# A change to a kernel

A Trainium2 kernel in Tile for eight cores. Each change is traced through the code before it is run; then its result is given, and at the end why.

## The inputs

From the reference program:

~~~python
D_MODEL = 1024
BATCH = 1
SEQ = 128
DEPTH = 2
DEC_BATCH = 1
DEC_SEQ = 512
PAST_LEN = 128
GRID_W = 64
MIX_WIDTH = D_MODEL
A_WIDTH = MIX_WIDTH // 2
A_HEADS = 4
A_DV = A_WIDTH // A_HEADS
A_DK = A_DV
QK = A_HEADS * A_DK
CONV_K = 3
DELTA_CHUNK = 64
B_WIDTH = MIX_WIDTH // 4
B_GROUPS = 4
B_GC = B_WIDTH // B_GROUPS
SGU_CHUNK = 128
C_WIDTH = MIX_WIDTH - A_WIDTH - B_WIDTH
POOL_WINDOWS = (2, 4, 8, 16)
C_GC = C_WIDTH // len(POOL_WINDOWS)
IN_SPLITS = (QK, QK, A_WIDTH, A_WIDTH, 2 * A_HEADS, 2 * A_HEADS, B_WIDTH, B_WIDTH, C_WIDTH)
IN_COLS = sum(IN_SPLITS)
FF_HIDDEN = ((8 * D_MODEL // 3 + 255) // 256) * 256
N_MOD = 6
EPS = 1e-6
kernel_name = 'hybrid_delta_sgu_pool_dit_step'
_first_inputs = setup_float32
_narrow_inputs = setup_float32
~~~

The reference program's inputs, by name, type and shape, before any split over the cores:

~~~text
x_prompt: bfloat16 [1, 128, 1024]
x_sample: bfloat16 [1, 512, 1024]
state_delta: bfloat16 [1, 2, 2, 4, 128, 128]
c: bfloat16 [1, 1024]
c_ctx: bfloat16 [1024]
w_in: bfloat16 [2, 1024, 2832]
conv_w: bfloat16 [2, 3, 1536]
a_log: bfloat16 [2, 2, 4]
dt_bias: bfloat16 [2, 2, 4]
delta_norm_g: bfloat16 [2, 128]
sgu_norm_g: bfloat16 [2, 256]
w_spatial: bfloat16 [2, 4, 128, 128]
b_spatial: bfloat16 [2, 4, 128]
w_pool: bfloat16 [2, 4, 64, 64]
pool_scale: bfloat16 [2, 256]
w_out: bfloat16 [2, 1024, 1024]
norm1_g: bfloat16 [2, 1024]
norm2_g: bfloat16 [2, 1024]
w_mod: bfloat16 [2, 1024, 6144]
b_mod: bfloat16 [2, 6144]
w_gu: bfloat16 [2, 1024, 5632]
w_down: bfloat16 [2, 2816, 1024]
norm_f: bfloat16 [1024]
~~~

## The kernel

This version passes the check below. Parts that the changes do not touch are left out, as marked.

~~~python
import numpy as np
import ml_dtypes
from concourse import mybir, bass
BF = mybir.dt.bfloat16
F32 = mybir.dt.float32
AF = mybir.ActivationFunctionType
ALU = mybir.AluOpType
AX = mybir.AxisListType
GRP = [list(range(8))]
EPS = 1e-6
NEG = -30000.0
QE = 0.128
NSLAB = 10
NMID = 6
NWARM = 8
def input_shard_spec():
    a8 = ("core_a", "core_b", "hbm")
    hd = ("core_a", "core_b")
    return {
        "x_prompt": (None, a8, None),
        "x_sample": (None, a8, None),
        "state_delta": (None, None, "hbm", hd, None, None),
        "w_down": (None, a8, None),
        "w_spatial": (None, hd, None, None),
        "b_spatial": (None, hd, None),
        "w_pool": (None, hd, None, "hbm"),
        "norm1_g": (None, a8),
        "norm2_g": (None, a8),
        "pool_scale": (None, a8),
        "sgu_norm_g": (None, a8),
        "a_log": (None, "hbm", hd),
        "dt_bias": (None, "hbm", hd),
    }
# ... lines 34 to 61 left out
def kernel(tc, ins, outs):
    nc = tc.nc
    V, A, G, T, SP = nc.vector, nc.scalar, nc.gpsimd, nc.tensor, nc.sync
# ... lines 65 to 77 left out
    with ExitStack() as es:
        P = es.enter_context(tc.sbuf_pool(name="persist", bufs=1))
        W2 = es.enter_context(tc.sbuf_pool(name="work", bufs=2))
        W1 = es.enter_context(tc.sbuf_pool(name="work1", bufs=1))
        WM = es.enter_context(tc.sbuf_pool(name="wmods", bufs=NSLAB))
        PB = es.enter_context(tc.psum_pool(name="pbig", bufs=2))
        PS = es.enter_context(tc.psum_pool(name="psm", bufs=4))
        def big(nm):
            return PB.tile([128, 1024], F32, name=nm, tag="big")
        def sm(nm):
            return PS.tile([128, 512], F32, name=nm, tag="sm")
        def pt(shape, dt, nm, tag=None):
            return P.tile(shape, dt, name=nm, tag=tag or nm)
        def regs(eng):
            p = eng.partition_id()
            return eng.snap(p), eng.snap(p // 2), eng.snap(p % 2)
# ... lines 94 to 100 left out
        I = Iw[:]
# ... lines 102 to 105 left out
        def nml(l):
            return cd[:, 384 + (l - 1) * 64:384 + l * 64]
# ... lines 108 to 114 left out
        wi = pt([128, 8, 688], BF, "wi", "wi")
# ... lines 116 to 120 left out
        chain_ = [None]
        def act(*a, **kw):
            return chained(lambda: A.activation(*a, **kw))
        def chained(f):
            if chain_[0] is None:
                i = f()
            else:
                with tc.issue_after(chain_[0]):
                    i = f()
            chain_[0] = i.ins
            return i
        def expset():
            chained(lambda: A.preload_act_table_set("natural_log_exp_and_others"))
        def siluset():
            chained(lambda: A.preload_act_table_set("silu_and_others"))
        SP.dma_start(out=stA[0:8, :], in_=ins["c"][0].rearrange("(a b) -> a b", b=128))
        SP.dma_start(out=stA[8:16, :], in_=ins["c_ctx"][:].rearrange("(a b) -> a b", b=128))
        A.dma_start(out=Iw[:], in_=id_d[:, :])
        A.dma_start(out=xl[0:64, :], in_=ins["x_sample"][0])
        A.dma_start(out=xl[64:80, :], in_=ins["x_prompt"][0])
        A.dma_start(out=pec[:], in_=col_d[:, :])
        def load_mod(l, j, gate=None):
            dst = WM.tile([128, 8, 128], BF, name="wmod", tag="wmod")
            if gate is not None:
                gate(dst[:, 0, 0:1])
            wv = ins["w_mod"][l].rearrange("(k p) (j n) -> j p k n", p=128, n=1024)
            SP.dma_start(out=dst[:], in_=wv[j][:, :, ds(pid * 128, 128)])
            return dst
        bmv = ins["b_mod"][:, :].rearrange("l (j b p) -> (l j) b p", b=8, p=128)
        SP.dma_start(out=stA[16:28, :], in_=bmv[:, ds(pid, 1), :].rearrange("a b p -> a (b p)"))
        G.dma_start(out=stA[28:30, :], in_=ins["norm1_g"][:, :])
        G.dma_start(out=stA[30:32, :], in_=ins["norm2_g"][:, :])
# ... lines 153 to 160 left out
        JJ = pt([128, 2, 128], BF, "JJ")
        G.dma_start(out=cd[:], in_=cdir_d[:, :])
        G.dma_start(out=adt[:, 0:2], in_=ins["a_log"][:, :, :].flatten().partition_broadcast(128))
        G.dma_start(out=adt[:, 2:4], in_=ins["dt_bias"][:, :, :].flatten().partition_broadcast(128))
        G.dma_start(out=stB[0:8, :], in_=ins["norm_f"][:].rearrange("(a b) -> a b", b=128))
        G.dma_start(out=stB[26:28, :], in_=ins["delta_norm_g"][:, :])
        G.dma_start(out=stB[28:30, 32:64], in_=ins["pool_scale"][:, :])
        G.dma_start(out=stB[28:30, 96:128], in_=ins["pool_scale"][:, :])
        G.dma_start(out=stB[30:32, :], in_=ins["b_spatial"][:, 0, :])
# ... lines 170 to 175 left out
        def wi_load(w, l, which):
            wv = ins["w_in"][l].rearrange("(k p) n -> p k n", p=128)
            cols = {
                "g": [(512, 16, 2048)],
                "q": [(0, 128, hh * 128)],
                "k": [(128, 128, 512 + hh * 128)],
                "v": [(256, 128, 1024 + hh * 128)],
                "z": [(384, 128, 1536 + hh * 128)],
                "t": [(528, 32, 2320 + pid * 32), (560, 32, 2320 + oth * 32), (592, 32, 2064 + pid * 32), (624, 64, 2576 + hh * 64)],
            }[which]
            for o, n, c in cols:
                SP.dma_start(out=w[:, :, o:o + n], in_=wv[:, :, c:c + n] if isinstance(c, int) else wv[:, :, ds(c, n)])
# ... lines 188 to 191 left out
        SP.dma_start(out=poolm[:], in_=pool_d[ds(hh, 1), :, :].rearrange("a p n -> (a p) n"))
        def xchg(o, i, **kw):
            xchgs([(o, i)], **kw)
        def xchgs(pairs, **kw):
            with tc.collective(replica_groups=GRP, shared_outs=[o for o, _ in pairs], sems=1) as cc:
                (recv,) = cc.sems
                inc = 0
                for o, i in pairs:
                    inc += cc.remote_dma_broadcast_einops(o, i, remote_sem=recv, **kw)
                cc.wait_inc(recv, inc, acquire=[o for o, _ in pairs])
        def xchgs_each(items):
            with tc.collective(replica_groups=GRP, shared_outs=[o for o, _, _ in items], sems=len(items)) as cc:
                incs = [cc.remote_dma_broadcast_einops(o, i, remote_sem=cc.sems[n], **kw) for n, (o, i, kw) in enumerate(items)]
                for n, (o, _, _) in enumerate(items):
                    cc.wait_inc(cc.sems[n], incs[n], acquire=[o])
        def pair(nm):
            return big(nm)
        def blk(ps, f):
            o = (f // 4) * 512 + (f % 4) * 80
            return ps[:, o:o + 80]
        def half(ps, h_):
            return ps[:, h_ * 512:h_ * 512 + 320].rearrange("p (f n) -> p f n", n=80)
        pst = sm("pst")
# ... lines 215 to 220 left out
        xf = pt([128, 8, 80], F32, "xf")
# ... lines 222 to 227 left out
        A.copy(xf[:, 4:8, 64:80], half(px, 1)[:, :, 64:80])
        def modmm(ps, o, w):
            for k in range(8):
                T.matmul(ps[:, o:o + 2], lhsT=w[:, k, :], rhs=cs[:, k, :], start=(k == 0), stop=(k == 7))
        pm = sm("pm0")
# ... lines 233 to 245 left out
        MA = pt([128, 8, 4], F32, "MA")
        xchg(MA[:], ma[:].rearrange("p a b -> p (a b)"), repeat="R p f -> S p R f")
        def full(src, nm, pool=None):
            t = (pool or W1).tile([128, 8, 80], F32, name=nm, tag=nm)
            G.tensor_copy(t[:, :, 0:64], src[:, :, 0:1].to_broadcast([128, 8, 64]))
            G.tensor_copy(t[:, :, 64:80], src[:, :, 1:2].to_broadcast([128, 8, 16]))
            return t
        def rstd(nm):
            sq = W1.tile([128, 8, 80], BF, name="sqx", tag="sqx")
            pss = sm("pss")
            for h_ in range(2):
                A.activation(sq[:, h_ * 4:h_ * 4 + 4, :], xf[:, h_ * 4:h_ * 4 + 4, :], AF.Square)
            for f in range(8):
                lastpe[0] = T.matmul(pss[:, 0:80], lhsT=ones[:], rhs=sq[:, f, :], start=(f == 0), stop=(f == 7)).ins
            r = W2.tile([128, 80], F32, name="r" + nm, tag="r")
            act(r[:], pss[:, 0:80], AF.Ln, bias=epc[:, 0:1], scale=1.0 / 1024)
            act(r[:], r[:], AF.Exp, scale=-0.5)
            return r
        def r8k(tl):
            return tl[:].rearrange("p k (r n) -> p k r n", r=8)
        def xs(XA_, k):
            return XA_[k // 4][0][:, k % 4, :]
        def xp(XA_, k):
            return XA_[k // 4][1][:, k % 4, :]
        def h_tiles():
            return [(W2.tile([128, 4, 64], BF, name=f"hs{i}", tag=f"hs{i}"), W2.tile([128, 4, 16], BF, name=f"hp{i}", tag=f"hp{i}")) for i in range(2)]
        def send(nm, hh_):
            XA = [(pt([128, 4, 512], BF, f"XS{i}{nm}", f"XS{i}"), pt([128, 4, 128], BF, f"XP{i}{nm}", f"XP{i}")) for i in range(2)]
            aps = [[t[:] for t in x] for x in XA]
            with tc.collective(replica_groups=GRP, shared_outs=aps[0] + aps[1], sems=2) as cc:
                incs = []
                for i in range(2):
                    incs.append(sum(cc.remote_dma_broadcast_einops(r8k(XA[i][j]), hh_[i][j][:], remote_sem=cc.sems[i], repeat="R p k f -> S p k R f") for j in range(2)))
                for i in range(2):
                    cc.wait_inc(cc.sems[i], incs[i], acquire=aps[i])
            warm(hh_[1][0])
            return XA
        def warm(dep):
            pwm = sm("pwm")
            with tc.issue_after(lastpe[0]):
                for _ in range(NWARM):
                    T.matmul(pwm[:], lhsT=dep[:].rearrange("p k n -> p (k n)")[:, 0:128], rhs=zer[:], start=True, stop=True)
        lastpe = [None]
        zer = pt([128, 512], BF, "zer")
        V.memset(zer[:], 0.0)
        def send_h(nm, afull, sfull):
            r = rstd(nm)
            xa = W1.tile([128, 8, 80], F32, name="xa", tag="xa")
            V.tensor_tensor(xa[:], xf[:], afull[:], ALU.mult)
            hh_ = h_tiles()
            for i in range(2):
                k_ = slice(i * 4, i * 4 + 4)
                V.tensor_tensor(xa[:, k_], xa[:, k_], r[:].unsqueeze(1).to_broadcast([128, 4, 80]), ALU.mult)
                V.tensor_tensor(hh_[i][0][:], xa[:, k_, 0:64], sfull[:, k_, 0:64], ALU.add)
                V.tensor_tensor(hh_[i][1][:], xa[:, k_, 64:80], sfull[:, k_, 64:80], ALU.add)
            return send(nm, hh_)
        def add_x(gf, srcs, base=None):
            tmp = W1.tile([128, 8, 80], F32, name="xtmp", tag="xtmp")
            for h_ in range(2):
                s_ = slice(h_ * 4, h_ * 4 + 4)
                V.tensor_tensor(tmp[:, s_, :], srcs[h_], gf[:, s_, :], ALU.mult)
                V.tensor_tensor(xf[:, s_, :], (base or xf)[:, s_, :], tmp[:, s_, :], ALU.add)
        def r8(ap):
            return ap.rearrange("p (r n) -> p r n", r=8)
        def proj(ps, w, c0, c1, XA_, ks=range(8)):
            n = c1 - c0
            for k in ks:
                T.matmul(ps[0:n, 0:512], lhsT=w[:, k, c0:c1], rhs=xs(XA_, k), start=(k == 0), stop=(k == 7))
                T.matmul(ps[0:n, 512:640], lhsT=w[:, k, c0:c1], rhs=xp(XA_, k), start=(k == 0), stop=(k == 7))
        Hn = [pt([128, 5, 128], BF, f"H{l}") for l in range(1, 7)]
        for l in range(6):
            V.memset(Hn[l][:], 0.0)
        epz = pt([128, 8, 2, 80], BF, "epz")
        ep1 = pt([128, 8, 80], BF, "ep1")
        ysd = pt([128, 5, 128], BF, "ysd")
        V.memset(ysd[:], 0.0)
        stp = pt([128, 2, 128], BF, "stp")
        r = rstd("a0")
        xr = W1.tile([128, 8, 80], F32, name="xa", tag="xa")
        V.tensor_tensor(xr[:], xf[:], r[:].unsqueeze(1).to_broadcast([128, 8, 80]), ALU.mult)
        hh_ = h_tiles()
        for i in range(2):
            k_ = slice(i * 4, i * 4 + 4)
            for s_, n0, n1 in ((0, 0, 64), (1, 64, 80)):
                n = n1 - n0
                E = V if s_ == 0 else G
                E.tensor_tensor(xr[:, k_, n0:n1], xr[:, k_, n0:n1], MA[:, k_, s_:s_ + 1].to_broadcast([128, 4, n]), ALU.mult)
                hlast = E.tensor_tensor(hh_[i][s_][:], xr[:, k_, n0:n1], MA[:, k_, 2 + s_:3 + s_].to_broadcast([128, 4, n]), ALU.add)
                if s_ == 0:
                    hs_last = hlast
        pst2 = sm("pst2")
# ... lines 337 to 353 left out
        def diags(l):
            with tc.issue_after(hs_last.ins):
                for c in (1, 0, 2):
                    for t in range(3):
                        V.tensor_scalar(dg[:, l * 9 + c * 3 + t, :], I, tap[:, c * 2 + l, t:t + 1], None, ALU.mult)
        def gate_w(l, w):
            g_ = pt([128, 8, 2], BF, f"gw{l}", "gw")
            v_ = w[:, :, 512:528].rearrange("p k (g i) -> p k g i", i=8)[:, :, :, ds(gi, 1)].rearrange("p k g i -> p k (g i)")
            for c, m in ((0, -1.0), (1, 1.0)):
                V.tensor_scalar(g_[:, :, c], v_[:, :, c], m, None, ALU.mult)
            return g_
        gw = gate_w(0, wi)
# ... lines 366 to 369 left out
        XA = send("a0", hh_)
        diags(0)
        gate = pt([128, 1], BF, "gate")
        G.tensor_copy(gate[:], XA[1][1][:, 0, 0:1])
        def after(dst):
            G.tensor_copy(dst, gate[0:dst.shape[0], :])
        for o in (256, 384, 528, 560, 592, 624):
# ... lines 377 to 380 left out
        G.dma_start(out=sng[:], in_=ins["sgu_norm_g"][:, :].flatten().partition_broadcast(128))
        G.dma_start(out=wsp[:], in_=ins["w_spatial"][:, 0].rearrange("l t s -> t l s"))
        G.dma_start(out=wpl[:], in_=ins["w_pool"][:, 0].rearrange("l c d -> c l d"))
        G.dma_start(out=s0[:], in_=ins["state_delta"][0, :, 0, 0].rearrange("l k e -> k l e"))
        def load_wo(l):
            wov = ins["w_out"][l]
            a_ = pt([128, 4, 1024], BF, f"woA{l}", "woA")
            b_ = pt([128, 4, 1024], BF, f"woB{l}", "woB")
            after(a_[:, 0, 0:1])
            after(b_[:, 0, 0:1])
            for d_ in range(2):
                for i_, r0 in enumerate((512, 768)):
                    o_ = d_ * 64 + i_ * 32
                    SP.dma_start(out=b_[o_:o_ + 32], in_=wov[r0:r0 + 256, :].rearrange("(h d p) n -> d p h n", d=2, p=32)[d_])
            SP.dma_start(out=a_[:], in_=wov[0:512, :].rearrange("(r p) n -> p r n", p=128))
            return a_, b_
        def load_gu(l):
            gv = ins["w_gu"][l].rearrange("(k p) n -> p k n", p=128)
            g_ = pt([128, 8, 704], BF, f"wg{l}", "wg")
            after(g_[:, 0, 0:1])
            after(g_[:, 0, 352:353])
            SP.dma_start(out=g_[:, :, 0:352], in_=gv[:, :, ds(pid * 352, 352)])
            SP.dma_start(out=g_[:, :, 352:704], in_=gv[:, :, ds(2816 + pid * 352, 352)])
            return g_
        def load_down(l):
            d_ = pt([128, 3, 1024], BF, f"wd{l}", "wd")
            after(d_[:, 0, 0:1])
            after(d_[0:96, 2, 0:1])
            SP.dma_start(out=d_[:, 0:2, :], in_=ins["w_down"][l][0:256, :].rearrange("(k p) n -> p k n", p=128))
            SP.dma_start(out=d_[0:96, 2, :], in_=ins["w_down"][l][256:352, :])
            return d_
        def late_consts():
            diags(1)
            sgh = pt([128, 64], F32, "sgh")
            V.tensor_scalar(sgh[:], sng[:], 0.5, None, ALU.mult)
            bsh = pt([128, 2], F32, "bsh")
            V.tensor_scalar(bsh[:], pv[:, 30:32], 0.5, None, ALU.mult)
            pws = sm("pws")
            for l in range(2):
                T.matmul(pws[:, l * 128:(l + 1) * 128], lhsT=wsp[:, l, :], rhs=I, start=True, stop=True)
            wsT = pt([128, 2, 128], BF, "wsT")
            V.tensor_copy(wsT[:], pws[:, 0:256].rearrange("p (l n) -> p l n", l=2))
            wp2 = pt([64, 2, 128], BF, "wp2")
            V.memset(wp2[:], 0.0)
            for d_ in range(2):
                V.tensor_scalar(wp2[:, :, d_ * 64 + 32:d_ * 64 + 64], wpl[:], dm[0:64, d_:d_ + 1], None, ALU.mult)
            return sgh, bsh, wsT, wp2
        LATE = [(0, j) for j in range(2, 6)] + [(1, j) for j in range(6)]
        slabs = [load_mod(l_, j, after) for l_, j in LATE[:4]]
        wo = load_wo(0)
        wgd = [load_gu(0), None]
        mhalf = pt([128, 5], F32, "mhalf")
        V.memset(mhalf[:], -0.5)
        GR = ((0, 3), (3, 5))
        a2a = dict(rearrange="R p S f -> S p R f")
        gather = dict(repeat="R p f -> S p R f")
        def mods(l, pm, o):
            modmm(pm, o * 2, slabs[l * 4 + o])
        def mods_out(l, pm):
            n, b0 = (4, 0) if l == 0 else (6, 4)
            m = pt([128, n, 2], F32, f"ml{l}")
            V.tensor_tensor(m[:], pm[:, 0:2 * n].rearrange("p (a s) -> p a s", s=2), mb_[:, b0:b0 + n].unsqueeze(2).to_broadcast([128, n, 2]), ALU.add)
            V.tensor_tensor(m[:], m[:], mg_[:, b0:b0 + n].unsqueeze(2).to_broadcast([128, n, 2]), ALU.mult)
            ML_ = pt([128, 8, 2 * n], F32, f"ML{l}")
            return ML_[:], m[:].rearrange("p a b -> p (a b)"), gather
        def mixer(l, w, gw, XA_):
            with tc.manual_schedule(engines={mybir.EngineType.PE, mybir.EngineType.Activation, mybir.EngineType.DVE}):
                return mixer_body(l, w, gw, XA_)
        def mixer_body(l, w, gw, XA_):
            sgh, bsh, wsT, wp2 = late
            def u5(ap):
                return ap.rearrange("p (u n) -> p u n", n=128)
            qts = {}
            def sel_a(c, ps, parts=(0, 1)):
                if c not in qts:
                    qts[c] = W2.tile([128, 640], BF, name="qt", tag="qt")
                for i in parts:
                    o, n = ((0, 512), (512, 128))[i]
                    A.activation(qts[c][:, o:o + n], ps[:, o:o + n], AF.Identity, scale=dm[:, 0:1])
            def sel_v(c, ps, parts=(0, 1)):
                for i in parts:
                    if i == 0:
                        V.scalar_tensor_tensor(qf[c][:, 1:513], ps[:, 511::-1], dm[:, 1:2], qts[c][:, 0:512], ALU.mult, ALU.add)
                    else:
                        V.scalar_tensor_tensor(qf[c][:, 515:643], ps[:, 639:511:-1], dm[:, 1:2], qts[c][:, 512:640], ALU.mult, ALU.add)
            def conv_feat(c, pc, tps=range(3)):
                for tp_ in tps:
                    D = dg[:, l * 9 + c * 3 + tp_, :]
                    T.matmul(pc[:, 0:512], lhsT=D, rhs=qf[c][:, tp_:tp_ + 512], start=(tp_ == 0), stop=(tp_ == 2))
                    T.matmul(pc[:, 512:640], lhsT=D, rhs=qf[c][:, 514 + tp_:514 + tp_ + 128], start=(tp_ == 0), stop=(tp_ == 2))
            def conv_tok(c, pc, t):
                o = t * 128 if t < 4 else 514
                for tp_ in range(3):
                    T.matmul(pc[:, t * 128:(t + 1) * 128], lhsT=qf[c][:, o + tp_:o + tp_ + 128], rhs=dg[:, l * 9 + c * 3 + tp_, :],
                             start=(tp_ == 0), stop=(tp_ == 2))
            def pj(ps, c, k0, k1):
                proj(ps, w, c * 128, c * 128 + 128, XA_, range(k0, k1))
            def lhx(t, k):
                return xs(XA_, k)[:, t * 128:(t + 1) * 128] if t < 4 else xp(XA_, k)
            tm = pt([128, 5, 160], F32, "tm")
            xz = pt([128, 8, 320], BF, "xz", "dp0")
            for i in range(2):
                V.tensor_copy(xz[:, i * 4:i * 4 + 4, 0:256], XA_[i][0][:, :, ds(vhf * 256, 256)])
                V.tensor_copy(xz[:, i * 4:i * 4 + 4, 256:320], XA_[i][1][:, :, ds(vhf * 64, 64)])
            psk = big("psk")
            pj(psk, 1, 0, 8)
# ... lines 487 to 490 left out
            for t in range(5):
                for k in range(8):
                    T.matmul(pgt[:, t * 2:t * 2 + 2], lhsT=lhx(t, k), rhs=gw[:, k, :], start=(k == 0), stop=(k == 7))
            gt = W2.tile([128, 2, 5], F32, name="gt", tag="gt")
            V.tensor_tensor(gt[:], pgt[:, 0:10].rearrange("p (t g) -> p g t", g=2), dtb[:, l, :].unsqueeze(2).to_broadcast([128, 2, 5]), ALU.add)
            ab = W2.tile([128, 2, 5], F32, name="ab", tag="ab")
            V.scalar_tensor_tensor(ab[:], gt[:], -1.0, gt[:], ALU.mult, ALU.max)
            sel_v(1, psk, (1,))
            act(ab[:], ab[:], AF.Exp, scale=-1.0)
            act(ab[:], ab[:], AF.Ln, bias=1.0)
            siluset()
            psq = big("psq")
# ... lines 503 to 505 left out
            hl_ = W2.tile([128, 2, 2, 5], BF, name="hl", tag="hl")
# ... lines 507 to 521 left out
            ghl = W2.tile([128, 2, 5], BF, name="ghl", tag="ghl")
            V.tensor_copy(ghl[:], gf4[:, :, 1, :])
            lb = W2.tile([128, 2, 5], F32, name="lb", tag="lb")
# ... lines 525 to 532 left out
            gcs = W2.tile([128, 2, 5], F32, name="gcs", tag="gcs")
            V.tensor_copy(gcs[:], pgc[:, 0:10].rearrange("p (a t) -> p a t", t=5))
            ex = W2.tile([128, 3, 5], F32, name="ex", tag="ex")
            V.tensor_tensor(ex[:, 1, :], gcs[:, 1], gcs[:, 0], ALU.subtract)
            sqk = W1.tile([128, 640], BF, name="sqk", tag="sqk")
            V.tensor_tensor(sqk[:], kc[:], kc[:], ALU.mult)
            qraw = W1.tile([128, 640], BF, name="qraw", tag="qraw")
            V.tensor_copy(qraw[:], psq[:, 0:640])
            pEs = [sm("pEA"), sm("pEB")]
            def cu(ps, u):
                g = 0 if u < 3 else 1
                o = (u - GR[g][0]) * 128
                return ps[g][:, o:o + 128]
            def decay_mm(g):
                u0, u1 = GR[g]
                T.matmul(u5(pEs[g][:, 0:(u1 - u0) * 128]), lhsT=I, rhs=mneg.unsqueeze(1).to_broadcast([128, u1 - u0, 128]), start=True, stop=False)
                for u in range(u0, u1):
                    for hl in range(2):
                        T.matmul(cu(pEs, u), lhsT=ghl[:, hl, u:u + 1].to_broadcast([128, 128]), rhs=tri, start=False, stop=(hl == 1 and u == u1 - 1))
# ... lines 552 to 559 left out
            lnn = W2.tile([128, 5], F32, name="lnn", tag="lnn")
            lcj = W2.tile([128, 2, 5], F32, name="lcj", tag="lcj")
# ... lines 562 to 583 left out
            rn0 = W2.tile([128, 5], F32, name="rn0", tag="rn0")
# ... lines 585 to 588 left out
            X = pt([128, 5, 128], BF, "X")
            U = pt([128, 5, 128], BF, "U")
            TT = pt([128, 5, 128], BF, "TT")
# ... lines 592 to 610 left out
            for o, n, f0, f1 in ((1, 512, 511, None), (515, 128, 639, 511)):
                q0 = W1.tile([128, n], BF, name=f"q0{n}", tag=f"q0{n}")
                G.tensor_scalar(q0[:], qraw[:, o - 1 if n == 512 else 512:640 if n == 128 else 512], dm[:, 0:1], None, ALU.mult)
                q1 = W1.tile([128, n], BF, name=f"q1{n}", tag=f"q1{n}")
# ... lines 615 to 617 left out
            g1 = W1.tile([128, 5, 96], F32, name="g1", tag="g1")
            th = W1.tile([128, 5, 96], F32, name="th", tag="th")
            s2 = W1.tile([128, 5, 64], F32, name="s2", tag="s2")
            gl = pt([128, 5, 96], F32, "gl")
            vn = W1.tile([128, 5, 32], BF, name="vn", tag="vn")
# ... lines 623 to 625 left out
            def tk(t):
                o = t * 160 if t < 3 else 512 + (t - 3) * 160
                return res["ptk"][:, o:o + 160]
            def tok(t, k0, k1):
                if t == 0 and k0 == 0:
                    res["ptk"] = big("ptk")
                for k in range(k0, k1):
                    T.matmul(tk(t), lhsT=lhx(t, k), rhs=w[:, k, 528:688], start=(k == 0), stop=(k == 7))
            def tok_out(t0, t1):
                o = t0 * 160 if t0 < 3 else 512 + (t0 - 3) * 160
                A.copy(tm[:, t0:t1, :], res["ptk"][:, o:o + (t1 - t0) * 160].rearrange("p (t c) -> p t c", c=160))
            def v_conv(t):
                if t == 0:
                    res["pcv"] = big("pcv")
                conv_tok(2, res["pcv"], t)
            def v_silu():
                act(vtm0[:], u5(res["pcv"][:, 0:640]), AF.Silu)
                G.tensor_tensor(vtm[:], vtm0[:], rn0[:].unsqueeze(2).to_broadcast([128, 5, 128]), ALU.mult)
            def selv(i):
                o, n = ((0, 256), (256, 256), (512, 128))[i]
                if i < 2:
                    V.scalar_tensor_tensor(qf[2][:, 1 + o:1 + o + n], psv[:, 511 - o:(511 - o - n if o == 0 else None):-1], dm[:, 1:2], qts[2][:, o:o + n], ALU.mult, ALU.add)
                else:
                    sel_v(2, psv, (1,))
            def gelu_sq(t0, t1):
                A.activation(g1[:, t0:t1], tm[:, t0:t1, 0:96], AF.Square, scale=0.044715 ** 0.5)
            def gelu_arg(t0, t1):
                V.scalar_tensor_tensor(g1[:, t0:t1], g1[:, t0:t1], 1.0, tm[:, t0:t1, 0:96], ALU.add, ALU.mult)
            def gelu_tanh(t0, t1):
                act(th[:, t0:t1], g1[:, t0:t1], AF.Tanh, scale=0.7978845608028654)
            def gelu_out(t0, t1):
                V.scalar_tensor_tensor(gl[:, t0:t1], th[:, t0:t1], 1.0, tm[:, t0:t1, 0:96], ALU.add, ALU.mult)
            def gelu_s2(t0, t1):
                A.activation(s2[:, t0:t1], gl[:, t0:t1, 0:64], AF.Square)
            gls = W1.tile([128, 5, 32], F32, name="gls", tag="gls")
            glm = W1.tile([128, 5, 2, 32], F32, name="glm", tag="glm")
            def sgu_norm():
                rv = W2.tile([128, 5], F32, name="rv", tag="rv")
                V.tensor_reduce(rv[:], s2[:], axis=AX.X, op=ALU.add)
                V.tensor_scalar(rv[:], rv[:], 1.0 / 64, 4 * EPS, ALU.mult, ALU.add)
                G.tensor_tensor(gls[:], gl[:, :, 0:32], sgh[:, l * 32:(l + 1) * 32].unsqueeze(1).to_broadcast([128, 5, 32]), ALU.mult)
                G.tensor_tensor(rv[:], rv[:], mhalf[:], ALU.pow)
                G.tensor_tensor(vn[:], gls[:], rv[:].unsqueeze(2).to_broadcast([128, 5, 32]), ALU.mult)
                G.tensor_tensor(glm[:], gl[:, :, 64:96].unsqueeze(2).to_broadcast([128, 5, 2, 32]), dm[:].unsqueeze(1).unsqueeze(3).to_broadcast([128, 5, 2, 32]), ALU.mult)
            def z_mm(k0, k1):
                if k0 == 0:
                    res["psz"] = big("psz")
                for k in range(k0, k1):
                    T.matmul(res["psz"][:, 0:320], lhsT=w[:, k, 384:512], rhs=xz[:, k, :], start=(k == 0), stop=(k == 7))
            def z_out():
                for lo, n, o in ((0, 64, 0), (64, 16, 256)):
                    act(epz[:, :, 0, lo:lo + n].rearrange("p (a r) n -> p a r n", a=2),
                        res["psz"][:, o:o + 4 * n].rearrange("p (r n) -> p r n", r=4).unsqueeze(1).to_broadcast([128, 2, 4, n]), AF.Silu)
            def pool_in():
                ppb = W1.tile([128, 5, 64], BF, name="ppb", tag="ppb")
                G.tensor_copy(ppb[:], tm[:, :, 96:160])
                res["ppb"] = ppb
            def cross_mm():
                res["pA"] = sm("pA")
                for t in range(3):
                    T.matmul(res["pA"][:, t * 128:(t + 1) * 128], lhsT=kc[:, (t + 1) * 128:(t + 2) * 128], rhs=kc[:, t * 128:(t + 1) * 128], start=True, stop=True)
            def cross_out():
                for t in range(3):
                    A.activation(Am[:, t, :], res["pA"][:, t * 128:(t + 1) * 128], AF.Identity, scale=ex[:, 0, t + 1:t + 2])
            L = lambda f, *a: (lambda: f(*a))
# ... lines 691 to 697 left out
            def run(d, lv):
                for f in d[lv]:
                    f()
            def hcs(tl, b, sel, u0, u1):
                return tl[:, u0:u1].rearrange("p u (g two b) -> p u g two b", two=2, b=b)[:, :, :, sel, :]
            def hc1(tl, u, b, sel):
                return tl[:, u, :].rearrange("p (g two b) -> p g two b", two=2, b=b)[:, :, sel, :]
            for lv in range(1, 7):
                b = 1 << lv
                ng = 64 // b
                h_ = Hn[lv - 1]
                def pvw(ps, g, o):
                    u0, u1 = GR[g]
                    return ps[:, o:o + (u1 - u0) * 64].rearrange("p (u g b) -> p u g b", u=u1 - u0, b=b)
                def pv1(ps, g, o, u):
                    o += (u - GR[g][0]) * 64
                    return ps[:, o:o + 64].rearrange("p (g b) -> p g b", b=b)
# ... lines 715 to 739 left out
            def acc(o, lhsT, rhs):
                return T.matmul(o, lhsT=lhsT, rhs=rhs, start=False, stop=True, skip_group_check=True)
            nx1 = W2.tile([128, 5], F32, name="nx1", tag="nx1")
            G.tensor_scalar(nx1[:], ex[:, 1, :], -1.0, None, ALU.mult)
            S = s0[:, l, :]
# ... lines 745 to 749 left out
            def wta(t):
                V.tensor_scalar(wTa[:, t, :], pw[:, t * 128:(t + 1) * 128], ex[:, 2, t - 1:t], -1.0, ALU.mult, ALU.mult)
# ... lines 752 to 755 left out
            pd = W1.tile([64, 640], BF, name="pd", tag="pd")
            A.copy(pd[:], ppl[0:64, 0:640])
            pzt = sm("pzt")
            def pz(i):
                return pzt[:, i * 128:(i + 1) * 128]
# ... lines 761 to 772 left out
            def vstep(i):
                vt = pt([128, 128], BF, f"vt{i}")
                V.tensor_copy(vt[:], pz(i))
                vts.append(vt)
            def gstep(i):
                acc(pz(i + 1), Gm[:, i, :], vts[i][:])
                pS = sm("pS")
                T.matmul(pS[:, 0:128], lhsT=kd[:, i, :], rhs=vts[i][:], start=True, stop=True)
                return pS
            def state(i, pS):
                Sn = pt([128, 128], BF, f"S{i}")
                V.scalar_tensor_tensor(Sn[:], Ss[i], ex[:, 2, i:i + 1], pS[:, 0:128], ALU.mult, ALU.add)
                Ss.append(Sn[:])
# ... lines 786 to 805 left out
            vtp = W2.tile([128, 128], BF, name="vtp", tag="vtp")
# ... lines 807 to 830 left out
            def o_mm(i):
                T.matmul(oreg[i], lhsT=Ss[i], rhs=qd[:, i * 128:(i + 1) * 128], start=True, stop=False)
                T.matmul(oreg[i], lhsT=vts[i][:], rhs=qkd[:, i, :], start=False, stop=True)
            op = pt([128, 8, 80], BF, "op")
            opv = op[:, :, 0:64].rearrange("p (u r) n -> p u r n", r=2)
            otp = W1.tile([128, 128], BF, name="otp", tag="otp")
            otA = W1.tile([128, 256], BF, name="otA", tag="otA")
            otB = W1.tile([128, 256], BF, name="otB", tag="otB")
            def flip(ps, nat, u_lo, u_hi):
                rev = ps[:, 255::-1]
                for j, u in enumerate((u_lo, u_hi)):
                    V.scalar_tensor_tensor(opv[:, u], rev[:, j * 128:(j + 1) * 128].rearrange("p (r n) -> p r n", r=2), dm[:, 1:2],
                                           nat[:, j * 128:(j + 1) * 128].rearrange("p (r n) -> p r n", r=2), ALU.mult, ALU.add)
# ... lines 844 to 864 left out
            for t in range(5):
                acc(pY[:, t * 128:(t + 1) * 128], ysd[:, t, :], I)
            A.activation(ep1[:, :, 0:64], r8(pY[:, 0:512]), AF.Identity, scale=pv[:, 28 + l:29 + l])
            A.activation(ep1[:, :, 64:80], r8(pY[:, 512:640]), AF.Identity, scale=pv[:, 28 + l:29 + l])
            A.copy(stp[:, l, :], pSp[:, 128:256])
            expset()
            if l == 0:
                pm = sm("pm1")
                for o in range(4):
                    mods(0, pm, o)
                mitem = mods_out(0, pm)
            EZ = pt([128, 8, 160], BF, "EZ")
            E1 = pt([128, 8, 80], BF, "E1")
            OA = pt([128, 8, 80], BF, "OA")
            items = [(EZ[:], epz[:].rearrange("p s a n -> p s (a n)"), a2a), (OA[:], op[:], a2a), (E1[:], ep1[:], a2a)]
            if l == 0:
                items.append(mitem)
            else:
                sta = pt([128, 8, 256], BF, "sta", "dp0")
                items.append((sta[:], stp[:].rearrange("p l e -> p (l e)"), gather))
            xchgs_each(items)
            pwm = sm("pwm")
            for _ in range(NMID):
                T.matmul(pwm[:], lhsT=I, rhs=zer[:], start=True, stop=True)
            if l == 0:
                MLs[0] = mitem[0]
                G.tensor_copy(gate[:], E1[:, 0, 0:1])
                slabs.extend(load_mod(l_, j, after) for l_, j in LATE[4:])
                wgd[1] = load_down(0)
            gcol = full(MLs[0][:, :, 0:2] if l == 0 else MLs[1][:, :, 4:6], "gf", W2)
            if l == 1:
                for l_ in range(2):
                    for d_ in range(2):
                        SP.dma_start(out=outs[2][0, l_, d_].rearrange("h k e -> k h e"),
                                     in_=sta[:].rearrange("p (h d) f -> p h d f", d=2)[:, :, d_, l_ * 128:(l_ + 1) * 128])
            ezv = EZ[:].rearrange("p (h d) n -> p h d n", d=2)
            e1v = E1[:].rearrange("p (h d) n -> p h d n", d=2)
            oav = OA[:].rearrange("p (h d) n -> p h d n", d=2)
            po = sm("po")
            os_ = W1.tile([128, 4, 80], BF, name="os", tag="os")
            V.tensor_tensor(os_[:], oav[:, :, 0, :], oav[:, :, 1, :], ALU.add)
            so = W1.tile([128, 4, 80], BF, name="so", tag="so")
            A.activation(so[:], os_[:], AF.Square, scale=1.0 / QE)
            T.matmul(po[:, 0:320].rearrange("p (h n) -> p h n", h=4), lhsT=ones[:], rhs=ezv[:, :, 0, 80:160], start=True, stop=False, skip_group_check=True)
            T.matmul(po[:, 0:320], lhsT=ones[:], rhs=so[:].rearrange("p h n -> p (h n)"), start=False, stop=True, skip_group_check=True)
            ro = W1.tile([128, 4, 80], F32, name="ro", tag="ro")
            act(ro[:], po[:, 0:320].rearrange("p (h n) -> p h n", h=4), AF.Ln, bias=epo[:, 0:1], scale=QE * QE / 128)
            act(ro[:], ro[:], AF.Exp, scale=-0.5)
            og = W1.tile([128, 4, 80], F32, name="og", tag="og")
            V.tensor_tensor(og[:].unsqueeze(2), os_[:].unsqueeze(2), ezv[:, :, ds(vq, 1), 0:80], ALU.mult)
            eb = W1.tile([128, 4, 80], BF, name="eb", tag="eb")
            V.tensor_tensor(eb[:], e1v[:, :, 0], e1v[:, :, 1], ALU.add)
            yh = W1.tile([128, 4, 80], BF, name="yh", tag="yh")
            V.scalar_tensor_tensor(yh[:], og[:], pv[:, 26 + l:27 + l], ro[:], ALU.mult, ALU.mult)
            pmx = pair("pmx")
            for f in range(8):
                for h_ in range(4):
                    T.matmul(blk(pmx, f), lhsT=wo[1][:, h_, f * 128:(f + 1) * 128], rhs=eb[:, h_, :], start=(f % 4 == 0 and h_ == 0), stop=True, skip_group_check=True)
            for f in range(8):
                for h_ in range(4):
                    acc(blk(pmx, f), wo[0][:, h_, f * 128:(f + 1) * 128], yh[:, h_, :])
            add_x(gcol, [half(pmx, 0), half(pmx, 1)])
        def ffn(XA_, wgd_, gc):
            g_, d_ = wgd_
            acts = []
            for j, (c0, n) in enumerate(((0, 128), (128, 128), (256, 96))):
                pg = big("pg")
                pu = big("pu")
                if j == 0:
                    for ks in (range(4), range(4, 8)):
                        proj(pg, g_, c0, c0 + n, XA_, ks)
                        proj(pu, g_, 352 + c0, 352 + c0 + n, XA_, ks)
                else:
                    proj(pg, g_, c0, c0 + n, XA_)
                    proj(pu, g_, 352 + c0, 352 + c0 + n, XA_)
                sg = W2.tile([128, 640], BF, name="sg", tag="sg")
                act(sg[0:n, :], pg[0:n, 0:640], AF.Silu)
                ac = pt([128, 640], BF, f"ac{j}")
                V.tensor_tensor(ac[0:n, :], pu[0:n, 0:640], sg[0:n, :], ALU.mult)
                acts.append((ac, n))
            expset()
            drs = []
            for h_ in range(2):
                dp = pt([128, 8, 320], BF, f"dp{h_}")
                for q_ in range(4):
                    f = h_ * 4 + q_
                    pdn = big("pdn")
                    for k, (ac, n) in enumerate(acts):
                        T.matmul(pdn[:, 0:512], lhsT=d_[0:n, k, f * 128:(f + 1) * 128], rhs=ac[0:n, 0:512], start=(k == 0), stop=(k == 2))
                        T.matmul(pdn[:, 512:640], lhsT=d_[0:n, k, f * 128:(f + 1) * 128], rhs=ac[0:n, 512:640], start=(k == 0), stop=(k == 2))
                    o0 = q_ * 80
                    if q_ % 2 == 0:
                        A.activation(dp[:, :, o0:o0 + 64], r8(pdn[:, 0:512]), AF.Identity, scale=gc[:, f, 0:1])
                        V.tensor_scalar(dp[:, :, o0 + 64:o0 + 80], r8(pdn[:, 512:640]), gc[:, f, 1:2], None, ALU.mult)
                    else:
                        V.tensor_scalar(dp[:, :, o0:o0 + 64], r8(pdn[:, 0:512]), gc[:, f, 0:1], None, ALU.mult)
                        A.activation(dp[:, :, o0 + 64:o0 + 80], r8(pdn[:, 512:640]), AF.Identity, scale=gc[:, f, 1:2])
                dr = pt([128, 8, 320], BF, f"dr{h_}", f"XS{h_}")
                xchg(dr[:], dp[:], rearrange="R p S f -> S p R f")
                drs.append(dr)
            psu = pair("psu")
            for h_ in range(2):
                for R_ in range(8):
                    T.matmul(psu[:, h_ * 512:h_ * 512 + 320], lhsT=I, rhs=drs[h_][:, R_, :], start=(R_ == 0), stop=(R_ == 7))
            for h_ in range(2):
                s_ = slice(h_ * 4, h_ * 4 + 4)
                V.tensor_tensor(xf[:, s_, :], xf[:, s_, :], half(psu, h_), ALU.add)
        MLs = [None, None]
        late = None
        for l in range(2):
            if l == 0:
                late = late_consts()
            mixer(l, wi if l == 0 else wi1, gw, XA)
            M, o = MLs[l], 2 if l == 0 else 6
            af = full(M[:, :, o + 2:o + 4], "af")
            sf = full(M[:, :, o:o + 2], "sf")
            XA = send_h(f"b{l}", af, sf)
            if l == 0:
                G.tensor_copy(gate[:], XA[1][1][:, 0, 0:1])
                wi1 = pt([128, 8, 688], BF, "wi1", "wi")
                for c in (0, 128, 256, 384, 512, 528, 560, 592, 624):
                    after(wi1[:, 0, c:c + 1])
                for c in "gkqvtz":
                    wi_load(wi1, 1, c)
                gw = gate_w(1, wi1)
                wo = load_wo(1)
            if l == 0:
                pm = sm("pm2")
                for o_ in range(6):
                    mods(1, pm, o_)
                mitem = mods_out(1, pm)
                xchgs_each([mitem])
                MLs[1] = mitem[0]
            ffn(XA, wgd, M[:, :, o + 4:o + 6])
            if l == 0:
                af = full(MLs[1][:, :, 2:4], "af")
                sf = full(MLs[1][:, :, 0:2], "sf")
                XA = send_h("a1", af, sf)
                G.tensor_copy(gate[:], XA[1][1][:, 0, 0:1])
                wgd = [load_gu(1), load_down(1)]
        xa = W1.tile([128, 8, 80], BF, name="xb", tag="xb")
        for h_ in range(2):
            k_ = slice(h_ * 4, h_ * 4 + 4)
            V.tensor_tensor(xa[:, k_], xf[:, k_], pv[:, h_ * 4:h_ * 4 + 4].unsqueeze(2).to_broadcast([128, 4, 80]), ALU.mult)
        sq = W1.tile([128, 8, 80], BF, name="sqx", tag="sqx")
        for h_ in range(2):
            A.activation(sq[:, h_ * 4:h_ * 4 + 4, :], xf[:, h_ * 4:h_ * 4 + 4, :], AF.Square)
        pss = sm("pssf")
        for f in range(8):
            T.matmul(pss[0:80, 0:1], lhsT=sq[:, f, :], rhs=ones[:, 0:1], start=(f == 0), stop=(f == 7))
        rt = W2.tile([80, 1], F32, name="rt", tag="rt")
        act(rt[:], pss[0:80, 0:1], AF.Ln, bias=epc[0:80, 0:1], scale=1.0 / 1024)
        act(rt[:], rt[:], AF.Exp, scale=-0.5)
        yts, YAs = [], []
        pxt = big("pxt")
        for h_ in range(2):
            for q_ in range(4):
                T.matmul(pxt[0:80, h_ * 512 + q_ * 128:h_ * 512 + (q_ + 1) * 128], lhsT=xa[:, h_ * 4 + q_, :], rhs=I, start=True, stop=True)
            yt = W2.tile([80, 512], BF, name="yt", tag="yt")
            if h_ == 0:
# ... lines 1025 to 1030 left out
        for h_ in range(2):
# ... lines 1032 to 1034 left out
~~~

## The check

Each version is built for the chip and then run in the instruction-level simulator with its race detector on. The run must end, and the outputs must be finite and agree with the reference within bounds. A version can fail by a data race, a semaphore race, a deadlock, NaN or inf, wrong values, a read of memory that it has not written, or a refusal by the build. The simulator fills memory that was never written with NaN and refuses most reads of bytes that still belong to an earlier tile. Tile gives a tile its slot at its first write; tiles of one tag take their slots in the order in which the code first writes them, while other ready work may be reordered; a deadlock over slots is found when the kernel is built.

## Change 1, to the kernel above

~~~diff
--- before.py
+++ after.py
@@ -10,7 +10,8 @@
 EPS = 1e-6
 NEG = -30000.0
 QE = 0.128
-NSLAB = 10
+FT = ((0, 128), (128, 128), (256, 96))
+NSLAB = 6
 NMID = 6
 NWARM = 8
 def input_shard_spec():
@@ -299,12 +300,35 @@
                 V.tensor_tensor(hh_[i][0][:], xa[:, k_, 0:64], sfull[:, k_, 0:64], ALU.add)
                 V.tensor_tensor(hh_[i][1][:], xa[:, k_, 64:80], sfull[:, k_, 64:80], ALU.add)
             return send(nm, hh_)
-        def add_x(gf, srcs, base=None):
+        def add_x(gf, srcs, then):
             tmp = W1.tile([128, 8, 80], F32, name="xtmp", tag="xtmp")
             for h_ in range(2):
                 s_ = slice(h_ * 4, h_ * 4 + 4)
                 V.tensor_tensor(tmp[:, s_, :], srcs[h_], gf[:, s_, :], ALU.mult)
-                V.tensor_tensor(xf[:, s_, :], (base or xf)[:, s_, :], tmp[:, s_, :], ALU.add)
+                V.tensor_tensor(xf[:, s_, :], xf[:, s_, :], tmp[:, s_, :], ALU.add)
+                then(h_, s_)
+        def bias_cols(sh, g_):
+            shb = W1.tile([128, 8, 2], BF, name="shb", tag="shb")
+            V.tensor_copy(shb[:], sh)
+            pb = sm("pb")
+            for j, (c0, n) in enumerate(FT):
+                for gu in range(2):
+                    o_ = (j * 2 + gu) * 2
+                    for k in range(8):
+                        lastpe[0] = T.matmul(pb[0:n, o_:o_ + 2], lhsT=g_[:, k, gu * 352 + c0:gu * 352 + c0 + n], rhs=shb[:, k, :], start=(k == 0), stop=(k == 7)).ins
+            bc = pt([128, 12], F32, "bc")
+            V.tensor_copy(bc[:, 0:8], pb[:, 0:8])
+            V.tensor_copy(bc[0:96, 8:12], pb[0:96, 8:12])
+            return bc
+        def send_raw(nm, hb, sh, g_):
+            r = rstd(nm)
+            bc = bias_cols(sh, g_)
+            XB = [pt([128, 4, 8, 80], BF, f"XB{i}{nm}", f"XS{i}") for i in range(2)]
+            RA = pt([128, 8, 80], F32, "RA")
+            warm(hb[1])
+            xchgs_each([(XB[i][:].rearrange("p k r n -> p k r n"), hb[i][:], dict(repeat="R p k f -> S p k R f")) for i in range(2)]
+                       + [(RA[:], r[:], dict(repeat="R p f -> S p R f"))])
+            return XB, RA, bc
         def r8(ap):
             return ap.rearrange("p (r n) -> p r n", r=8)
         def proj(ps, w, c0, c1, XA_, ks=range(8)):
@@ -478,7 +502,7 @@
             def lhx(t, k):
                 return xs(XA_, k)[:, t * 128:(t + 1) * 128] if t < 4 else xp(XA_, k)
             tm = pt([128, 5, 160], F32, "tm")
-            xz = pt([128, 8, 320], BF, "xz", "dp0")
+            xz = pt([128, 8, 320], BF, "xz")
             for i in range(2):
                 V.tensor_copy(xz[:, i * 4:i * 4 + 4, 0:256], XA_[i][0][:, :, ds(vhf * 256, 256)])
                 V.tensor_copy(xz[:, i * 4:i * 4 + 4, 256:320], XA_[i][1][:, :, ds(vhf * 64, 64)])
@@ -880,7 +904,7 @@
             if l == 0:
                 items.append(mitem)
             else:
-                sta = pt([128, 8, 256], BF, "sta", "dp0")
+                sta = pt([128, 8, 256], BF, "sta", "xz")
                 items.append((sta[:], stp[:].rearrange("p l e -> p (l e)"), gather))
             xchgs_each(items)
             pwm = sm("pwm")
@@ -889,9 +913,10 @@
             if l == 0:
                 MLs[0] = mitem[0]
                 G.tensor_copy(gate[:], E1[:, 0, 0:1])
-                slabs.extend(load_mod(l_, j, after) for l_, j in LATE[4:])
-                wgd[1] = load_down(0)
-            gcol = full(MLs[0][:, :, 0:2] if l == 0 else MLs[1][:, :, 4:6], "gf", W2)
+                slabs.extend(load_mod(l_, j, after) for l_, j in LATE[4:8])
+            gcol = full(MLs[0][:, :, 0:2] if l == 0 else MLs[1][:, :, 4:6], "gf")
+            o = 4 if l == 0 else 8
+            af = full(MLs[l][:, :, o:o + 2], "af")
             if l == 1:
                 for l_ in range(2):
                     for d_ in range(2):
@@ -923,84 +948,100 @@
             for f in range(8):
                 for h_ in range(4):
                     acc(blk(pmx, f), wo[0][:, h_, f * 128:(f + 1) * 128], yh[:, h_, :])
-            add_x(gcol, [half(pmx, 0), half(pmx, 1)])
-        def ffn(XA_, wgd_, gc):
+            hb = [W2.tile([128, 4, 80], BF, name=f"hb{i}", tag=f"hs{i}") for i in range(2)]
+            add_x(gcol, [half(pmx, 0), half(pmx, 1)], lambda h_, s_: V.tensor_tensor(hb[h_][:], xf[:, s_, :], af[:, s_, :], ALU.mult))
+            return hb
+        def ffn(XB, RA, bc, wgd_, gc, mid):
             g_, d_ = wgd_
+            rv = RA[:].rearrange("p r n -> p (r n)")
             acts = []
-            for j, (c0, n) in enumerate(((0, 128), (128, 128), (256, 96))):
+            def pr(ps, c0, n, ks=range(8)):
+                for k in ks:
+                    x = XB[k // 4][:, k % 4].rearrange("p r n -> p (r n)")
+                    T.matmul(ps[0:n, 0:512], lhsT=g_[:, k, c0:c0 + n], rhs=x[:, 0:512], start=(k == 0), stop=(k == 7))
+                    T.matmul(ps[0:n, 512:640], lhsT=g_[:, k, c0:c0 + n], rhs=x[:, 512:640], start=(k == 0), stop=(k == 7))
+            for j, (c0, n) in enumerate(FT):
                 pg = big("pg")
                 pu = big("pu")
-                if j == 0:
-                    for ks in (range(4), range(4, 8)):
-                        proj(pg, g_, c0, c0 + n, XA_, ks)
-                        proj(pu, g_, 352 + c0, 352 + c0 + n, XA_, ks)
-                else:
-                    proj(pg, g_, c0, c0 + n, XA_)
-                    proj(pu, g_, 352 + c0, 352 + c0 + n, XA_)
+                for ks in (range(4), range(4, 8)) if j == 0 else (range(8),):
+                    pr(pg, c0, n, ks)
+                    pr(pu, 352 + c0, n, ks)
+                if j == 1:
+                    mid()
+                tg = W1.tile([128, 640], F32, name="tg", tag="xtmp")
+                V.tensor_tensor(tg[0:n, :], pg[0:n, 0:640], rv[0:n], ALU.mult)
                 sg = W2.tile([128, 640], BF, name="sg", tag="sg")
-                act(sg[0:n, :], pg[0:n, 0:640], AF.Silu)
+                sb = W1.tile([128, 640], BF, name="sb", tag="sqk")
+                sr = W1.tile([128, 640], BF, name="sr", tag="qraw")
+                for s_, lo, hi in ((0, 0, 64), (1, 64, 80)):
+                    act(r8(sg[0:n, :])[:, :, lo:hi], r8(tg[0:n, :])[:, :, lo:hi], AF.Silu, bias=bc[0:n, j * 4 + s_:j * 4 + s_ + 1])
+                    G.tensor_scalar(r8(sb[0:n, :])[:, :, lo:hi], r8(sg[0:n, :])[:, :, lo:hi], bc[0:n, j * 4 + 2 + s_:j * 4 + 3 + s_], None, ALU.mult)
+                V.tensor_tensor(sr[0:n, :], sg[0:n, :], rv[0:n], ALU.mult)
                 ac = pt([128, 640], BF, f"ac{j}")
-                V.tensor_tensor(ac[0:n, :], pu[0:n, 0:640], sg[0:n, :], ALU.mult)
+                V.tensor_tensor(sr[0:n, :], pu[0:n, 0:640], sr[0:n, :], ALU.mult)
+                V.tensor_tensor(ac[0:n, :], sr[0:n, :], sb[0:n, :], ALU.add)
                 acts.append((ac, n))
             expset()
             drs = []
             for h_ in range(2):
-                dp = pt([128, 8, 320], BF, f"dp{h_}")
+                dps = [pt([128, 8, 2, 80], BF, f"dp{h_}{e_}", (None, "epz", "xz", "tm")[h_ * 2 + e_]) for e_ in range(2)]
                 for q_ in range(4):
                     f = h_ * 4 + q_
                     pdn = big("pdn")
                     for k, (ac, n) in enumerate(acts):
                         T.matmul(pdn[:, 0:512], lhsT=d_[0:n, k, f * 128:(f + 1) * 128], rhs=ac[0:n, 0:512], start=(k == 0), stop=(k == 2))
                         T.matmul(pdn[:, 512:640], lhsT=d_[0:n, k, f * 128:(f + 1) * 128], rhs=ac[0:n, 512:640], start=(k == 0), stop=(k == 2))
-                    o0 = q_ * 80
-                    if q_ % 2 == 0:
-                        A.activation(dp[:, :, o0:o0 + 64], r8(pdn[:, 0:512]), AF.Identity, scale=gc[:, f, 0:1])
-                        V.tensor_scalar(dp[:, :, o0 + 64:o0 + 80], r8(pdn[:, 512:640]), gc[:, f, 1:2], None, ALU.mult)
-                    else:
-                        V.tensor_scalar(dp[:, :, o0:o0 + 64], r8(pdn[:, 0:512]), gc[:, f, 0:1], None, ALU.mult)
-                        A.activation(dp[:, :, o0 + 64:o0 + 80], r8(pdn[:, 512:640]), AF.Identity, scale=gc[:, f, 1:2])
-                dr = pt([128, 8, 320], BF, f"dr{h_}", f"XS{h_}")
-                xchg(dr[:], dp[:], rearrange="R p S f -> S p R f")
-                drs.append(dr)
+                    for s_, lo, hi in ((0, 0, 64), (1, 64, 80)):
+                        src, dst = r8(pdn[:, 0:640])[:, :, lo:hi], dps[q_ % 2][:, :, q_ // 2, lo:hi]
+                        if q_ % 2 == 0:
+                            A.activation(dst, src, AF.Identity, scale=gc[:, f, s_:s_ + 1])
+                        else:
+                            V.tensor_scalar(dst, src, gc[:, f, s_:s_ + 1], None, ALU.mult)
+                for e_ in range(2):
+                    dr = pt([128, 8, 160], BF, f"dr{h_}{e_}", "EZ" if h_ == e_ == 0 else None)
+                    drs.append((dr[:], dps[e_][:].rearrange("p r q n -> p r (q n)"), a2a))
+            xchgs_each(drs)
             psu = pair("psu")
-            for h_ in range(2):
+            for i, (dr, _, _) in enumerate(drs):
+                h_, e_ = divmod(i, 2)
+                ps = psu[:, h_ * 512 + e_ * 160:h_ * 512 + e_ * 160 + 160]
                 for R_ in range(8):
-                    T.matmul(psu[:, h_ * 512:h_ * 512 + 320], lhsT=I, rhs=drs[h_][:, R_, :], start=(R_ == 0), stop=(R_ == 7))
-            for h_ in range(2):
-                s_ = slice(h_ * 4, h_ * 4 + 4)
-                V.tensor_tensor(xf[:, s_, :], xf[:, s_, :], half(psu, h_), ALU.add)
+                    T.matmul(ps, lhsT=I, rhs=dr[:, R_, :], start=(R_ == 0), stop=(R_ == 7))
+                x = xf[:, h_ * 4 + e_:h_ * 4 + 4:2, :]
+                V.tensor_tensor(x, x, ps.rearrange("p (q n) -> p q n", q=2), ALU.add)
         MLs = [None, None]
         late = None
         for l in range(2):
             if l == 0:
                 late = late_consts()
-            mixer(l, wi if l == 0 else wi1, gw, XA)
+            hb = mixer(l, wi if l == 0 else wi1, gw, XA)
             M, o = MLs[l], 2 if l == 0 else 6
-            af = full(M[:, :, o + 2:o + 4], "af")
-            sf = full(M[:, :, o:o + 2], "sf")
-            XA = send_h(f"b{l}", af, sf)
+            XB, RA, bc = send_raw(f"b{l}", hb, M[:, :, o:o + 2], wgd[0])
             if l == 0:
-                G.tensor_copy(gate[:], XA[1][1][:, 0, 0:1])
+                G.tensor_copy(gate[:], RA[:, 0, 0:1])
+                slabs.extend(load_mod(l_, j, after) for l_, j in LATE[8:])
+                wgd[1] = load_down(0)
                 wi1 = pt([128, 8, 688], BF, "wi1", "wi")
                 for c in (0, 128, 256, 384, 512, 528, 560, 592, 624):
                     after(wi1[:, 0, c:c + 1])
                 for c in "gkqvtz":
                     wi_load(wi1, 1, c)
+            def mid():
+                if l == 0:
+                    pm = sm("pm2")
+                    for o_ in range(6):
+                        mods(1, pm, o_)
+                    mitem = mods_out(1, pm)
+                    xchgs_each([mitem])
+                    MLs[1] = mitem[0]
+            ffn(XB, RA, bc, wgd, M[:, :, o + 4:o + 6], mid)
+            if l == 0:
                 gw = gate_w(1, wi1)
-                wo = load_wo(1)
-            if l == 0:
-                pm = sm("pm2")
-                for o_ in range(6):
-                    mods(1, pm, o_)
-                mitem = mods_out(1, pm)
-                xchgs_each([mitem])
-                MLs[1] = mitem[0]
-            ffn(XA, wgd, M[:, :, o + 4:o + 6])
-            if l == 0:
                 af = full(MLs[1][:, :, 2:4], "af")
                 sf = full(MLs[1][:, :, 0:2], "sf")
                 XA = send_h("a1", af, sf)
                 G.tensor_copy(gate[:], XA[1][1][:, 0, 0:1])
+                wo = load_wo(1)
                 wgd = [load_gu(1), load_down(1)]
         xa = W1.tile([128, 8, 80], BF, name="xb", tag="xb")
         for h_ in range(2):
~~~

### Trace

1. The diff, hunk by hunk.
 - Constants: `FT` is added; `NSLAB` goes 10 to 6 (ring `wmod`).
 - `add_x` takes a callback `then`. New `bias_cols` (tiles `shb`, `pb` in tag `sm`, `bc`). New `send_raw` (`XB{i}` in tag `XS{i}`, `RA`, three semaphores).
 - `xz` leaves tag `dp0` for its own tag `xz`; `sta` moves from `dp0` to `xz`.
 - In the mixer, `LATE[4:]` becomes `LATE[4:8]`, `load_down(0)` leaves, `gf` goes from `W2` to `W1`, and `af` is built there.
 - The mixer returns `hb` (tags `hs0`, `hs1`).
 - `ffn` is rewritten: scaling by `rv`, biases from `bc`, scratch in `xtmp`, `sqk`, `qraw`; four `dps` in tags `dp00`, `epz`, `xz`, `tm`; four `dr` in `EZ`, `dr01`, `dr10`, `dr11`; one exchange; the sum in `psu`.
 - The main loop uses `send_raw`, passes `mid`, and moves `gate_w`, `load_wo(1)`, `load_down(0)` and the last two slab loads.

2. Slabs. `LATE` has 4 + 6 = 10 entries. Assuming the two slabs used before it (their calls are left out) take slots 0 and 1, `LATE[:4]` takes slots 2 to 5, filling six. Inside mixer 0, `mods(0, pm, o)` for o = 0..3 reads `slabs[0..3]`. Only then does `LATE[4:8]` ask for slots 0, 1, 2, 3, and the last readers of all four precede it. `LATE[8:]` asks for slots 4 and 5, whose readers are `mods(0, pm, 2)` and `mods(0, pm, 3)`. `mods(1, pm, o_)` reads `slabs[4 + o_]`, 4 to 9, and the list has ten entries before `ffn` calls `mid()`. This is sound.

3. Modulation columns. For l = 0, `ML_` holds gate, shift, scale, gate at 0:2, 2:4, 4:6, 6:8. `o = 4` in the mixer gives scale, and the main loop's `o = 2` passes shift 2:4 and final gate 6:8. For l = 1, 8:10 is scale, 6:8 shift, 10:12 gate. `MLs[0] = mitem[0]` is executed before `af = full(MLs[l]...)`. The indices agree with the removed lines.

4. The bias columns. `o_ = (j * 2 + gu) * 2`: j = 0 gives 0 and 2, j = 1 gives 4 and 6, j = 2 gives 8 and 10. All lie in one bank. Does `start=(k == 0)` of a later group damage an earlier one? The Trainium skill's PSUM page says that a first matmul clears written-bits, not data, over the bank and the quadrants written. Each group has finished its eight matmuls before the next one starts, so nothing still accumulates. The copies read columns 0:8 on 128 partitions and 8:12 on 96, exactly those written. `bias=bc[0:n, j * 4 + s_...]` is gate, and `j * 4 + 2 + s_` is up.

5. Values. `tg = pg * r`, `sg = Silu(tg + bg)`, `sb = sg * bu`, `sr = pu * (sg * r)`, `ac = sr + sb`, which is sg * (pu * r + bu). Every partition of `r` holds the same sum, since `lhsT=ones[:]`. Columns of `XB` run as r * 80 + n; `RA` has the same order, and `r8(...)[:, :, 0:64]` and `[64:80]` split sample and prompt. GpSimd reads only `sg` and `bc`, both SBUF; each Vector instruction here has at most one PSUM tensor input. All legal.

6. `hb`, `XB`, `RA`. `hb[h_]` is written in full by `then`, h_ = 0 and 1, before `send_raw` reads it. `warm(hb[1])` takes 128 of 320 columns. `XB{i}` is 4 * 8 * 80 * 2 = 5120 bytes, which the old `dr` in tag `XS{i}` already needed. Readers of the earlier `XS{i}` tile all lie in mixer 0 or before. Each of the three outputs has its own semaphore and its own `wait_inc`.

7. Down projection. q_ = 0..3 goes to `dps[q_ % 2][:, :, q_ // 2]`, so e_ = 0 holds f = h*4 and h*4+2. `xf[:, h_ * 4 + e_:h_ * 4 + 4:2, :]` names the same pair. `ps` runs at h*512 + e*160 for 160 columns, inside one bank; a group is complete before the next start there. The arithmetic closes.

8. Tags of the four `dps`, one by one; pool `P` has `bufs=1`. First write of each in `ffn` for l = 0, h_ = 0: q_ = 0 writes `dps[0]`, q_ = 1 writes `dps[1]`; for h_ = 1, tags `xz` and `tm`.
 - `dp00`: own slot.
 - `xz`: `xz = pt([128, 8, 320], BF, "xz")` is a new tile in every mixer call. Order of first writes: xz(0), dp10(0), xz(1), sta, dp10(1). Each predecessor's last reader comes earlier in the code. Closed.
 - `tm`: `tm = pt([128, 5, 160], F32, "tm")`, also inside the mixer; 3200 bytes against 2560. Closed.
 - `dr00` in `EZ`: `EZ = pt(...)` is likewise made per mixer call, and its readers end with `og`. Closed.

9. Tag `epz`. The printed tile is `epz = pt([128, 8, 2, 80], BF, "epz")`, next to `ep1` and `ysd`, before the loop over layers and outside `mixer_body`. So there is one tile for both layers. Question: is it released before dp01 of layer 0 needs its only slot?
 Accessors in the printed lines: in mixer 0, `z_out` writes `epz[:, :, 0, ...]`, and the exchange item `(EZ[:], epz[:]..., a2a)` reads it. In mixer 1, the same closure and the same item access the same tile again. A slot comes free only when all accessors of its tile are done, so the release lies after the exchange of mixer 1.

10. Following that wait. First trip of `ffn`, h_ = 0, q_ = 1: `V.tensor_scalar(dst, src, ...)` is the first write of dp01 and waits for `epz` to be released. The exchange `xchgs_each(drs)` needs dp01, then `psu`, then `V.tensor_tensor(x, x, ...)` into `xf`, then `send_h("a1", ...)`, then the `XA` that mixer 1 projects with `proj`. `z_mm` there multiplies `xz`, which is copied from that `XA`, and `z_out` writes `epz` from `res["psz"]`. The release therefore waits on an access that needs dp01's data. This is a closed cycle, true data dependence all the way, so no reordering breaks it.
 Could `mixer_body` rebind `epz` in a left-out line? The printed lines show only the outer one; the diff edits no such line, and the outer tile would then have no use.

11. Remaining places. `gf` and `af` with one buffer in `W1`: each successor is written after the predecessor's `add_x` reads. `sqk`, `qraw`, `xtmp` keep their sizes. `mid` uses one `sm` tile among four and needs none of the `big` slots. Space: the slab ring gives back 8 KiB and the two old `dp` slots 10 KiB, while the new `xz`, `dp00`, `dr`, `RA` tiles take about 18 KiB and `gf` gives back 2.5 KiB, so there is no material growth.

12. Weighing. The arithmetic, the indices and the other tag sharings close. The one fault found is dp01 sharing the single `epz` slot with a tile that layer 1 still uses. It holds on every schedule and is met when slots are given out, before any value is computed. The forecast is a deadlock over slots, found by the build.

Verdict before the run: it deadlocks (chance of passing: 6 in 100).

### Result

The version deadlocked.

~~~text
concourse.bass_interp.DeadlockException: Deadlock detected!
Tile dp01_1524 (needed by I-1541, InstTensorScalarPtr from kernel.py::999) is waiting for a slot of tag 'epz' of pool 'persist' (bufs=1); all of that tag's slots are held by epz_242.
Tile pdn_1565 (needed by I-1566, InstMatmult from kernel.py::992) is waiting for a slot of tag 'big' of pool 'pbig' (bufs=2); all of that tag's slots are held by pdn_1534, pdn_1552.
Tile af_2382 (needed by I-2383, InstTensorCopy from kernel.py::251) is waiting for a slot of tag 'af' (without tag= or offset=, a tile's tag is its name) of pool 'work1' (bufs=1); all of that tag's slots are held by af_1653.
If the tiles on a line above must be live at the same time, raise bufs= for their tag or give some of them another tag.
Core 0, ins I-1542, InstTensorScalarPtr from kernel.py::999 deadlocked waiting for instruction I-1541, InstTensorScalarPtr from kernel.py::999 to start in instruction I-1542
Core 0, ins I-1560, InstTensorScalarPtr from kernel.py::999 deadlocked waiting for instruction I-1559, InstTensorScalarPtr from kernel.py::999 to start in instruction I-1560
Core 0, ins I-1567, InstMatmult from kernel.py::993 deadlocked waiting for instruction I-1566, InstMatmult from kernel.py::992 to start in instruction I-1567
Core 0, ins I-1568, InstMatmult from kernel.py::992 deadlocked waiting for instruction I-1566, InstMatmult from kernel.py::992 to start in instruction I-1568
Core 0, ins I-1568, InstMatmult from kernel.py::992 deadlocked waiting for instruction I-1567, InstMatmult from kernel.py::993 to start in instruction I-1568
Core 0, ins I-1569, InstMatmult from kernel.py::993 deadlocked waiting for instruction I-1568, InstMatmult from kernel.py::992 to start in instruction I-1569
Core 0, ins I-1569, InstMatmult from kernel.py::993 deadlocked waiting for instruction I-1567, InstMatmult from kernel.py::993 to start in instruction I-1569
[cut]
~~~

## Trying a fix

Steps 9 and 10 found it: dp01_1524, needed by I-1541, wants the one slot of tag 'epz', held by epz_242 until mixer 1. The pdn and af lines follow from it. A repair can give dp01 a slot whose earlier tile is finished; work1's 'xa' qualifies.

~~~diff
--- before.py
+++ after.py
@@ -985,5 +985,5 @@
             drs = []
             for h_ in range(2):
-                dps = [pt([128, 8, 2, 80], BF, f"dp{h_}{e_}", (None, "epz", "xz", "tm")[h_ * 2 + e_]) for e_ in range(2)]
+                dps = [W1.tile([128, 8, 2, 80], BF, name="dp01", tag="xa") if (h_, e_) == (0, 1) else pt([128, 8, 2, 80], BF, f"dp{h_}{e_}", (None, None, "xz", "tm")[h_ * 2 + e_]) for e_ in range(2)]
                 for q_ in range(4):
                     f = h_ * 4 + q_
~~~

Tag 'xa' now runs xr, dp01 of layer 0, xa of send_h("a1"), dp01 of layer 1. Each predecessor's readers come earlier, and xa already needs xf, hence the finished exchange. The slot is 2560 bytes and dp01 needs 2560, so space does not grow. The remaining risk is a second fault hidden by the stop in the build: a race around the four-way exchange, or bf16 rounding of the unnormalised hb. No such fault shows in the printed lines. Chance of passing: 80 in 100.

The patched version passed the check.

The run confirms the cure within the check's bounds; the patched version was not run on a chip. The patch cures the fault: dp01 waits only for tiles of `xa` that are finished by then, and the later `xa` reads `xf`, which already needs the exchange. It gives up only the sharing of `epz`. That no left-out line makes trouble over `xa` was not shown beforehand; the pass supports it. The printed lines show no other place that needs mending.

## Why change 1 failed

Pool `persist` has `bufs=1`, and a tag's slot stays with its tile until that tile's last access; the rule rests on the code and on the message's "all of that tag's slots are held". Before the change, no other tile in the printed lines asked for tag `epz`, so one tile made outside the layer loop could serve both layers without anything waiting for its slot.

On a chip. The build stops while the instructions are being ordered, so no program exists and nothing reaches a chip.

The trace in hindsight. Steps 9 and 10 decided it, and they hold. Step 11 is wrong in one detail: the `af` made for `send_h("a1", ...)` is read in `send_h`, not in `add_x`, though its successor in mixer 1 still comes after that read.

Step 8's order of tenants also holds, because `xz` and `tm` are created inside `mixer_body`. Step 10's doubt about a hidden rebinding of `epz` is settled by the holder that the message names. Step 2 rested on left-out lines for the first two slabs, as it said. Step 11 gave its space sum only roughly; the patch adds nothing to that sum, since dp01 fits the existing 2560-byte slot of `xa`. The passing run of the patched version bears out the closed checks on indices, bias columns and exchanges within the check's bounds.

To carry over. When a change gives a tile the tag of an existing one, so that the new tile must wait for the existing one's slot, find where the existing tile is created relative to the layer loop and trace its last access; if that access waits, directly or through other instructions, for an access of the new tile, the slot can never be handed over.
